# A change to a kernel

A Trainium2 kernel in raw Bass. Each change is traced through the code before it is run; then its result is given, and at the end why.

## The inputs

From the reference program:

~~~python
D_MODEL = 1024
BATCH = 1
SEQ = 256
DEPTH = 2
HEAD_DIM = 64
ROPE_THETA = 10000.0
RMS_EPS = 1e-6
ATTN_HEADS = 8
ATTN_WIDTH = ATTN_HEADS * HEAD_DIM
MOBA_BLOCK = 256
MOBA_TOPK = 3
MOBA_QUERY_CHUNK = 16
NEG_INF = -1e30
CONV_WIDTH = 512
CONV_GROUPS = 8
CONV_KERNEL = 3
RET_HEADS = 4
RET_QK_WIDTH = RET_HEADS * HEAD_DIM
RET_V_DIM = 2 * HEAD_DIM
RET_V_WIDTH = RET_HEADS * RET_V_DIM
RET_CHUNK = 128
N_BRANCHES = 3
IN_PROJ_WIDTH = 3 * ATTN_WIDTH + 3 * CONV_WIDTH + 2 * RET_QK_WIDTH + 2 * RET_V_WIDTH + N_BRANCHES * D_MODEL
D_FF = 3584
N_EXPERTS = 8
TOP_K = 2
D_FF_EXPERT = 3584
N_DENSE = (DEPTH + 1) // 2
N_MOE = DEPTH // 2
kernel_name = "hybrid_moba_shortconv_retention_moe_block"
_drawn_inputs = setup_inputs
def setup_inputs(seed: int = 0) -> dict:
    key = jax.random.key(seed)
    ks = jax.random.split(key, 20)
    f32 = jnp.float32
    def nrm(k, shape, scale):
        return jax.random.normal(k, shape, f32) * scale
    def gain(k, shape):
        return 1.0 + 0.02 * jax.random.normal(k, shape, f32)
    return {
        "x": nrm(ks[0], (BATCH, SEQ, D_MODEL), 1.0),
        "mix_norm_w": gain(ks[1], (DEPTH, D_MODEL)),
        "w_in": nrm(ks[2], (DEPTH, D_MODEL, IN_PROJ_WIDTH), D_MODEL ** -0.5),
        "conv_w": nrm(ks[3], (DEPTH, CONV_KERNEL, CONV_WIDTH), CONV_KERNEL ** -0.5),
        "conv_b": nrm(ks[4], (DEPTH, CONV_WIDTH), 0.01),
        "ret_norm_w": gain(ks[5], (DEPTH, RET_V_WIDTH)),
        "w_br_attn": nrm(ks[6], (DEPTH, ATTN_WIDTH, D_MODEL), ATTN_WIDTH ** -0.5),
        "w_br_conv": nrm(ks[7], (DEPTH, CONV_WIDTH, D_MODEL), CONV_WIDTH ** -0.5),
        "w_br_ret": nrm(ks[8], (DEPTH, RET_V_WIDTH, D_MODEL), RET_V_WIDTH ** -0.5),
        "w_out": nrm(ks[9], (DEPTH, D_MODEL, D_MODEL), D_MODEL ** -0.5),
        "ffn_norm_w": gain(ks[10], (DEPTH, D_MODEL)),
        "dense_w_gate": nrm(ks[11], (N_DENSE, D_MODEL, D_FF), D_MODEL ** -0.5),
        "dense_w_up": nrm(ks[12], (N_DENSE, D_MODEL, D_FF), D_MODEL ** -0.5),
        "dense_w_down": nrm(ks[13], (N_DENSE, D_FF, D_MODEL), D_FF ** -0.5),
        "moe_router": nrm(ks[14], (N_MOE, D_MODEL, N_EXPERTS), D_MODEL ** -0.5),
        "moe_w_gate": nrm(ks[15], (N_MOE, N_EXPERTS, D_MODEL, D_FF_EXPERT), D_MODEL ** -0.5),
        "moe_w_up": nrm(ks[16], (N_MOE, N_EXPERTS, D_MODEL, D_FF_EXPERT), D_MODEL ** -0.5),
        "moe_w_down": nrm(ks[17], (N_MOE, N_EXPERTS, D_FF_EXPERT, D_MODEL), D_FF_EXPERT ** -0.5),
        "final_norm_w": gain(ks[18], (D_MODEL,)),
    }
def setup_inputs(seed=0):
    import zlib
    import numpy as np
    out = dict(_drawn_inputs(seed))
    spreads = {}
    factors = {}
    for name, (base, spread) in spreads.items():
        noise = np.random.default_rng([zlib.crc32(name.encode()), seed]).standard_normal(out[name].shape)
        drawn = base * np.exp(spread * noise) if base else spread * noise
        out[name] = __import__('jax').numpy.asarray(drawn.astype(out[name].dtype))
    for name, factor in factors.items():
        out[name] = (out[name] * factor).astype(out[name].dtype)
    return out
~~~

## The kernel

This version passes the check below. Parts that the changes do not touch are left out, as marked.

~~~python
from contextlib import ExitStack
import numpy as np
import concourse.bass as bass
from concourse import mybir
F32 = mybir.dt.float32
F32R = mybir.dt.float32r
BF16 = mybir.dt.bfloat16
I32 = mybir.dt.int32
U32 = mybir.dt.uint32
ALU = mybir.AluOpType
ACT = mybir.ActivationFunctionType
AX_X = mybir.AxisListType.X
P = 128
DEPTH = 2
SEQ = 256
D = 1024
KT = D // P
# ... lines 18 to 22 left out
BT = BR_W // P
FF = 3584
FCH = FF // 512
NEXP = 8
# ... lines 27 to 32 stand in the diff
BR_ATTN, BR_CONV, BR_RET, OUT_PROJ = 22, 28, 32, 36
CONST_PARTS = (("ident", 128), ("cos", 128), ("sin", 128), ("decay", 512), ("xi", 256), ("zeta", 4),
               ("iota", 128), ("before", 128), ("ones", 128), ("pick", 640))
CONST_AT = {}
# ... lines 37 to 40 left out
def shape_constants():
    c = np.zeros((P, CONST_W), np.float32)
    def put(name, a):
        lo, hi = CONST_AT[name]
        c[:a.shape[0], lo:hi] = a
# ... lines 46 to 62 left out
    put("before", np.triu(np.ones((P, P)), 1))
# ... lines 64 to 70 left out
    def __init__(self, sem, per_layer=0):
        self.sem, self.per_layer = sem, per_layer
    def wait(self, eng, k, layer=0):
# ... lines 74 to 76 left out
        self.sem, self.eng, self.n = sem, eng, 0
# ... lines 78 to 81 left out
def hybrid_trunk_kernel(nc, x, mix_norm_w, w_in, conv_w, conv_b, ret_norm_w, w_br_attn, w_br_conv,
# ... lines 83 to 86 left out
    with ctx:
        at = [(nc.sbuf_base + 31) // 32 * 32]
        def place(name, shape, dt):
            size = int(np.prod(shape[1:])) * (2 if dt == BF16 else 4)
            t = nc.alloc_sbuf_tensor_at(name, shape, dt, offset=at[0])
            at[0] += (size + 31) // 32 * 32
            return t
        raw = place("raw", [P, RAW, UNIT], F32)
        w_hi = place("w_hi", [P, SPLIT, UNIT], F32R)
        w_lo = place("w_lo", [P, SPLIT, UNIT], F32R)
        res = place("res", [P, 2, D], F32)
        wide = place("wide", [P, 2, D], F32)
# ... lines 99 to 101 left out
        norm_w = place("norm_w", [5, D], F32)
# ... lines 103 to 106 left out
        router = place("router", [P, KT, NEXP], F32)
        rt = place("rt", [P, KT, 2 * NEXP], F32R)
# ... lines 109 to 132 left out
        assert at[0] <= nc.sbuf_usable_end, at[0]
        gates = nc.alloc_sbuf_tensor_at("gates", [P, 2, D], F32, offset=gates_at)
        ret_o = nc.alloc_sbuf_tensor_at("ret_o", [P, 2, BR_W], F32, offset=v_at)
# ... lines 136 to 141 left out
        dn_act = place("dn_act", [P, 2, 512], F32)
        dn_sil = place("dn_sil", [P, 2, 512], F32)
        dnT_hi = place("dnT_hi", [P, 4, SEQ], F32R)
        dnT_lo = place("dnT_lo", [P, 4, SEQ], F32R)
        at[0] = after_xT
        tok_hi = place("tok_hi", [P, 2, D], F32R)
        tok_lo = place("tok_lo", [P, 2, D], F32R)
        ex_hi = place("ex_hi", [P, KT, P], F32R)
# ... lines 150 to 161 stand in the diff
        top_f = place("top_f", [P, 2, NEXP], F32)
        first = place("first", [P, 2, NEXP], F32)
        second = place("second", [P, 2, NEXP], F32)
        chosen = place("chosen", [P, 2, NEXP], F32)
        share = place("share", [P, 2, NEXP], F32)
        slot_of = place("slot_of", [P, 2, NEXP], F32)
# ... lines 168 to 174 stand in the diff
            return cst[0:rows, lo:hi]
        ident = const("ident")
        def sem(name):
            return ctx.enter_context(nc.semaphore(name))
        def signal(name, per_layer=0):
            return Signal(sem(name), per_layer)
        x_in = [sem("x_in0"), sem("x_in1")]
        first_norm_w_in = sem("first_norm_w_in")
        norm_w_in = sem("norm_w_in")
# ... lines 184 to 189 stand in the diff
        spare_set = sem("spare_set")
        zeros_set = sem("zeros_set")
        pads_set = sem("pads_set")
        masks_cast = sem("masks_cast")
# ... lines 194 to 198 left out
        sq_summed = sem("sq_summed")
        root_ready = sem("root_ready")
        norm_w_ps = sem("norm_w_ps")
        normed = sem("normed")
# ... lines 203 to 210 stand in the diff
        qT_ready = signal("qT_ready", 1)
        kT_ready = signal("kT_ready", 1)
        scores_ps = signal("scores_ps", 2)
        max_ready = signal("max_ready", 2)
# ... lines 215 to 241 left out
        gate_ready = signal("gate_ready", 6)
        merged = signal("merged", 6)
        mergedT_ps = signal("mergedT_ps", 4)
# ... lines 245 to 256 stand in the diff
        tok_hi_ready = sem("tok_hi_ready")
        tok_lo_ready = sem("tok_lo_ready")
        router_hi = sem("router_hi")
# ... lines 260 to 271 left out
        gathered_ps = sem("gathered_ps")
        ex_hi_ready = sem("ex_hi_ready")
        ex_lo_ready = sem("ex_lo_ready")
# ... lines 275 to 281 stand in the diff
        out_stored = sem("out_stored")
        MIX0 = (0, MIX_UNITS + FFN_UNITS)
        DENSE0 = MIX_UNITS
        MOE0 = 2 * MIX_UNITS + FFN_UNITS
# ... lines 286 to 301 stand in the diff
        def _(sp):
            for t in range(2):
# ... lines 304 to 315 stand in the diff
                return w[bass.ds(row, 2 * P), :].rearrange("(k p) n -> p k n", p=P)
            def load_mixer(layer):
                n = MIX0[layer]
                for c, chunk in enumerate(CHUNKS):
                    if layer == 0 and c == 1:
                        sp.dma_start(chan_rows[0:8, :], ret_norm_w.rearrange("l (c p) -> (l c) p", p=P)).then_inc(params_in, 16)
                        sp.dma_start(chan_rows[8:32, :], conv_w.rearrange("l j (c p) -> (l j c) p", p=P))\
                                .then_inc(params_in, 16)
                        sp.dma_start(chan_rows[32:40, :], conv_b.rearrange("l (c p) -> (l c) p", p=P)).then_inc(params_in, 16)
                        sp.dma_start(probs[:, 0, :], masks).then_inc(params_in, 16)
                        sp.dma_start(router[:], moe_router[0].rearrange("(k p) e -> p k e", p=P)).then_inc(params_in, 16)
                    for half in range(2):
                        load(n, wide_unit(w_in[layer], half * 512, chunk * 512))
                        n += 1
                    if c in (10, 12, 13):
                        w = {10: w_br_attn, 12: w_br_conv, 13: w_br_ret}[c]
                        for h in range(2):
                            load(n, deep_unit(w[layer], h * 2 * P))
                            n += 1
                for h in range(4):
                    load(n, deep_unit(w_out[layer], h * 2 * P))
                    n += 1
            load_mixer(0)
            gate, up, down = dense_w_gate[0], dense_w_up[0], dense_w_down[0]
            for h in range(2):
                load(DENSE0 + h, wide_unit(gate, h * 512, 0))
            with sp.Fori(0, 6) as i:
                for h in range(2):
                    load(DENSE0 + 2 + h, wide_unit(up, h * 512, i * 512), i)
                for h in range(2):
                    load(DENSE0 + 4 + h, wide_unit(gate, h * 512, i * 512 + 512), i)
                for h in range(2):
                    load(DENSE0 + 6 + h, deep_unit(down, i * 512 + h * 2 * P), i)
            for h in range(2):
                load(DENSE0 + 38 + h, wide_unit(up, h * 512, (FCH - 1) * 512))
            for h in range(2):
                load(DENSE0 + 40 + h, deep_unit(down, (FCH - 1) * 512 + h * 2 * P))
            load_mixer(1)
# ... lines 354 to 380 stand in the diff
            sp.wait_ge(out_stored, 32)
        @block.gpsimd
        def _(pool):
# ... lines 384 to 387 left out
        def _(pe):
# ... lines 389 to 394 left out
            def wide_unit(j, x_hi, x_lo, kt0, banks, r=0):
                wait_split(pe, j, r)
                s = j % SPLIT
                for k in range(4):
                    cols = slice(k * 512, k * 512 + 512)
                    for t, bank in enumerate(banks):
                        tok = slice(t * P, t * P + P)
                        last = three(ps[:, bank, :], x_hi[:, kt0 + k, tok], x_lo[:, kt0 + k, tok],
                                     w_hi[:, s, cols], w_lo[:, s, cols],
                                     start=(kt0 == 0 and k == 0), stop=(kt0 == 4 and k == 3))
                last.then_inc(unit_used, 1)
            def deep_unit(j, x_hi, x_lo, kt0, banks, start, stop, r=0):
                wait_split(pe, j, r)
                s = j % SPLIT
                for k in range(2):
                    for t, pair in enumerate(banks):
                        tok = slice(t * P, t * P + P)
                        for half, bank in enumerate(pair):
                            cols = slice(k * 1024 + half * 512, k * 1024 + half * 512 + 512)
                            last = three(ps[:, bank, :], x_hi[:, kt0 + k, tok],
                                         x_lo[:, kt0 + k, tok], w_hi[:, s, cols], w_lo[:, s, cols],
                                         start=(start and k == 0), stop=(stop and k == 1))
                last.then_inc(unit_used, 1)
            def channel_unit(j, kt0, bank0):
                wait_split(pe, j, 0)
                s = j % SPLIT
                for k in range(4):
                    for cb in range(4):
                        cols = slice(k * 512 + cb * P, k * 512 + cb * P + P)
                        o = ps[:, bank0 + cb // 2, (cb % 2) * SEQ:(cb % 2) * SEQ + SEQ]
                        last = three(o, w_hi[:, s, cols], w_lo[:, s, cols], xT_hi[:, kt0 + k, :],
                                     xT_lo[:, kt0 + k, :], start=(kt0 == 0 and k == 0 and cb % 2 == 0),
                                     stop=(kt0 == 4 and k == 3))
                last.then_inc(unit_used, 1)
            SUMS, EX_SUMS = ((4, 5), (6, 7)), ((2, 3),)
            BRANCH = ((4, 6), (5, 7))
            def transpose(o, i):
                return nc.tensor.transpose(o, i, ident[0:i.shape[0], 0:i.shape[0]])
# ... lines 433 to 435 left out
            def deep_pair(j, x_hi, x_lo, kt0, banks, r=0):
                wait_split(pe, j + 1, r)
                for t, pair in enumerate(banks):
                    tok = slice(t * P, t * P + P)
                    for u in range(2):
                        s = (j + u) % SPLIT
# ... lines 442 to 447 left out
                        if t == 1:
                            last.then_inc(unit_used, 1)
# ... lines 450 to 464 left out
            def first_pair(q, j, banks):
# ... lines 466 to 474 left out
                if q:
                    pe.wait_ge(res_added, 2 * q)
# ... lines 477 to 486 left out
                half_products(0, 1).then_inc(unit_used, 1)
                half_products(1, 1).then_inc(unit_used, 1)
            def mixer(L):
# ... lines 490 to 604 left out
                for h in range(2):
                    deep_unit(base + BR_ATTN + h, yA_hi, yA_lo, 2 * h, BRANCH, h == 0, h == 1)
# ... lines 607 to 619 left out
                for h in range(2):
                    deep_unit(base + BR_CONV + h, yC_hi, yC_lo, 2 * h, BRANCH, h == 0, h == 1)
# ... lines 622 to 624 left out
                for h in range(2):
                    deep_unit(base + BR_RET + h, yA_hi, yA_lo, 2 * h, BRANCH, h == 0, h == 1)
# ... lines 627 to 635 left out
                wide_unit(n + 34, xT_hi, xT_lo, 0, [0, 1])
                turn_merged(0, 2)
                wide_unit(n + 35, xT_hi, xT_lo, 4, [0, 1])
# ... lines 639 to 641 left out
                deep_unit(base + OUT_PROJ, xT_hi, xT_lo, 0, sums, True, False)
                turn_merged(1, 0)
                deep_unit(base + OUT_PROJ + 1, xT_hi, xT_lo, 2, sums, False, False)
                mT_hi.wait(pe, 4, L)
                mT_lo.wait(pe, 4, L)
                norm_weights(2 * L + 1, [6, 7])
                deep_pair(base + OUT_PROJ + 2, xT_hi, xT_lo, 4, sums)
            def dense():
# ... lines 650 to 656 stand in the diff
                    last.then_inc(dnT_ps, 1)
                with pe.Fori(0, 6) as i:
                    for h in range(2):
                        wide_unit(DENSE0 + 2 + h, xT_hi, xT_lo, 4 * h, [2, 3], i)
                    pe.wait_ge(dn_silu, i + 1)
                    wide_unit(DENSE0 + 4, xT_hi, xT_lo, 0, [0, 1], i)
                    turn(i + 1)
                    wide_unit(DENSE0 + 5, xT_hi, xT_lo, 4, [0, 1], i)
                    pe.wait_ge(dnT_hi_ready, i + 1)
                    pe.wait_ge(dnT_lo_ready, i + 1)
                    for h in range(2):
                        deep_unit(DENSE0 + 6 + h, dnT_hi, dnT_lo, 2 * h, SUMS, False, False, i)
                for h in range(2):
                    wide_unit(DENSE0 + 38 + h, xT_hi, xT_lo, 4 * h, [2, 3])
                turn(FCH)
                norm_weights(2, [0, 1])
                pe.wait_ge(dnT_hi_ready, FCH)
                pe.wait_ge(dnT_lo_ready, FCH)
                deep_pair(DENSE0 + 40, dnT_hi, dnT_lo, 0, SUMS)
            def route():
                pe.wait_ge(router_lo, 1)
                turn_normed(3, 0)
                pe.wait_ge(res_added, 6)
                for t in range(2):
                    pe.wait_ge(xT_lo_ready, 14 + 2 * t)
                    tok = slice(t * P, t * P + P)
                    for k in range(KT):
                        mm(ps[:, 0, 2 * t * NEXP:2 * (t + 1) * NEXP], xT_hi[:, k, tok],
                           rt[:, k, :], start=(k == 0), stop=False, skip_group_check=True)
                        last = mm(ps[:, 0, 2 * t * NEXP:(2 * t + 1) * NEXP], xT_lo[:, k, tok],
                                  rt[:, k, 0:NEXP], start=False, stop=(k == KT - 1), skip_group_check=True)
# ... lines 688 to 691 left out
                mm(ps[:, 7, 0:8], const("before"), chosen[:, 0, :], start=True, stop=True)
                mm(ps[:, 7, 8:16], const("ones"), chosen[:, 0, :], start=True, stop=False)
                mm(ps[:, 7, 8:16], const("before"), chosen[:, 1, :], start=False, stop=True).then_inc(places_ps, 1)
# ... lines 695 to 705 left out
            def experts(base, done):
                gather(done + 1)
                for h in range(2):
                    pe.wait_ge(ex_lo_ready, 2 * done + h + 1)
                    wide_unit(base + h, ex_hi, ex_lo, 4 * h, [0])
                def expert(e, last_one):
                    r = e * FCH
# ... lines 713 to 719 stand in the diff
                        last = mm(ps[:, 7, SEQ:SEQ + 1], put_in[:, t, :].bitcast(F32),
                                  share[:, t, bass.ds(e, 1)], start=(t == 0), stop=(t == 1))
# ... lines 722 to 728 stand in the diff
                    with pe.Fori(0, 6) as i:
                        v = r + i
                        pe.wait_ge(ex_silu, f + i + 1)
                        for h in range(2):
                            wide_unit(base + 4 + h, ex_hi, ex_lo, 4 * h, [0], v)
                        turn(f + i + 1)
                        for h in range(2):
                            wide_unit(base + 6 + h, ex_hi, ex_lo, 4 * h, [1], v)
                        pe.wait_ge(exT_lo_ready, f + i + 1)
                        for h in range(2):
                            deep_unit(base + 8 + h, exT_hi, exT_lo, 2 * h, EX_SUMS, False, False, v)
                    turn(f + FCH)
                    if not last_one:
                        gather(e + (done + 2))
                    pe.wait_ge(exT_lo_ready, f + FCH)
                    for h in range(2):
                        deep_unit(base + 40 + h, exT_hi, exT_lo, 2 * h, EX_SUMS, False, h == 1, r)
                    if not last_one:
                        pe.wait_ge(ex_lo_ready, e * 2 + (2 * done + 4))
                        for h in range(2):
                            wide_unit(base + FFN_UNITS + h, ex_hi, ex_lo, 4 * h, [0], r)
                    pe.wait_ge(ey_lo_ready, e + (done + 1))
                    pe.wait_ge(put_back_ready, e + (done + 1))
                    for t in range(2):
                        for half in range(2):
                            o, cols = ps[:, 4 + 2 * t + half, :], slice(half * 512, half * 512 + 512)
                            mm(o, put_back[:, t * P:t * P + P], ey_hi[:, cols], start=True, stop=False)
                            last = mm(o, put_back[:, t * P:t * P + P], ey_lo[:, cols], start=False, stop=True)
                        last.then_inc(back_ps, 1)
                with pe.Fori(0, NEXP - 1) as e:
                    expert(e, False)
                expert(NEXP - 1, True)
# ... lines 761 to 770 left out
            experts(MOE0, 0)
            pe.wait_ge(routed, 1)
            flag = pe.value_load(crowded[0:1, 0:1], min_val=0, max_val=1)
            with pe.If(flag > 0):
                experts(CROWD0, NEXP)
            norm_weights(4, [0, 1])
        @block.scalar
        def _(act):
# ... lines 779 to 785 left out
            def root(t):
                chain(run(wide[:, t, :], res[:, t, :], ACT.Square, accum_out=stat[:, t:t + 1]))
                run(stat[:, 2 + t:3 + t], stat[:, t:t + 1], ACT.Sqrt, scale=1.0 / D, bias=EPS)\
# ... lines 789 to 797 left out
            def cross(q, n):
                split_hi(act, n)
                ready_root(q)
                act.wait_ge(res_added, 2 * q - 1)
# ... lines 802 to 804 left out
                act.wait_ge(res_added, 2 * q)
# ... lines 806 to 809 left out
            def mixer(L):
# ... lines 811 to 832 left out
                def turn_merged(half, bank0):
                    for t in range(2):
                        mergedT_ps.wait(act, 2 * half + t + 1, L)
                        run(xT_hi[:, 4 * half:4 * half + 4, t * P:t * P + P],
                            ps[:, bank0 + t, :].rearrange("p (k t) -> p k t", k=4), ACT.Copy).then_inc(mT_hi.sem, 1)
                for m in range(3, MIX_UNITS):
                    act.wait_ge(unit_used, base + m - 2)
                    if m == 4 and L == 0:
                        act.wait_ge(params_in, 16 * 5)
                        run(msk[:], probs[:, 0, :], ACT.Copy).then_inc(masks_cast, 1)
                    if m == 8:
                        run(v_attn[:], ps[:, 0:2, :], ACT.Copy).then_inc(v_copied.sem, 1)
                        qkT_ps.wait(act, 1, L)
                        run(qT[:].rearrange("p c t -> p (c t)"), ps[:, 4:6, :].rearrange("p b n -> p (b n)"),
                            ACT.Copy).then_inc(qT_ready.sem, 1)
                    if m == 10:
                        exps(0)
                    if m == 12:
                        run(v_ret[:], ps[:, 0:2, :], ACT.Copy).then_inc(v_copied.sem, 1)
                    if m == 13:
                        turn_probs(0)
                    if m == 14:
                        run(conv_c.rearrange("p c t -> p (c t)"), ps[:, 2:4, :].rearrange("p b n -> p (b n)"),
                            ACT.Copy).then_inc(conv_c_copied.sem, 1)
# ... lines 857 to 860 left out
                    if m == 18:
                        turn_attention(1)
                        ret_qkT_ps.wait(act, 1, L)
                        run(rqT[:].rearrange("p c t -> p (c t)"), ps[:, 5, :], ACT.Copy).then_inc(rqT_ready.sem, 1)
                        conv_y_ready.wait(act, 1, L)
                        run(yC_hi[:], conv, ACT.Copy).then_inc(conv_hi.sem, 1)
# ... lines 867 to 879 left out
                    if m == 26:
                        ret_yT_ps.wait(act, 1, L)
                        for c in range(BT):
                            last = run(yA_hi[:, c, :], ps[:, c // 2, (c % 2) * SEQ:(c % 2) * SEQ + SEQ], ACT.Copy,
# ... lines 884 to 901 left out
                    split_hi(act, base + m)
            def dense():
                def silu(n):
                    run(dn_sil[:], ps[:, 0:2, :], ACT.Silu).then_inc(dn_silu, 1)
                def turn(i):
                    act.wait_ge(dnT_ps, i)
                    run(dnT_hi[:].rearrange("p k (t n) -> p t k n", t=2),
                        ps[:, 2:4, :].rearrange("p t (k n) -> p t k n", k=4), ACT.Copy).then_inc(dnT_hi_ready, 1)
                split_hi(act, DENSE0 + 3)
                act.wait_ge(unit_used, DENSE0 + 2)
                silu(0)
                split_hi(act, DENSE0 + 4)
                with act.Fori(0, 6) as i:
                    split_hi(act, DENSE0 + 5, i)
                    split_hi(act, DENSE0 + 6, i)
                    turn(i + 1)
                    split_hi(act, DENSE0 + 7, i)
                    act.wait_ge(unit_used, i * RAW + (DENSE0 + 6))
                    silu(i + 1)
                    for j in (8, 9, 10):
                        split_hi(act, DENSE0 + j, i)
                split_hi(act, DENSE0 + 41)
                turn(FCH)
            def experts(base, done):
                def take_gathered(n):
                    for half in range(2):
                        act.wait_ge(gathered_ps, n + half)
                        run(ex_hi[:, 4 * half:4 * half + 4, :],
                            ps[:, 5 + half, :].rearrange("p (k t) -> p k t", k=4), ACT.Copy).then_inc(ex_hi_ready, 1)
                def expert(e, last_one):
                    r = e * FCH
# ... lines 933 to 959 stand in the diff
                        split_hi(act, base + 43, r)
                    else:
                        ready_root(4 + done // NEXP)
                    act.wait_ge(unit_used, r * RAW + (base + FFN_UNITS))
                    act.wait_ge(slot_w_ready, e + (done + 1))
                    run(ey_hi[:], ps[:, 2:4, :].rearrange("p b n -> p (b n)"), ACT.Copy, scale=slot_w[:, 0:1])\
# ... lines 966 to 975 stand in the diff
            act.wait_ge(spare_set, 1)
            ready_root(0)
            for t in range(2):
# ... lines 979 to 981 left out
            split_hi(act, 0)
            turn_normed(0, 1)
            split_hi(act, 1)
            split_hi(act, 2)
# ... lines 986 to 988 left out
            cross(2, MIX0[1])
            mixer(1)
            run(rt[:, :, 0:NEXP], router[:], ACT.Copy).then_inc(router_hi, 1)
            cross(3, MOE0)
            for t in range(2):
                act.wait_ge(normed, 7 + t)
                run(tok_hi[:, t, :], wide[:, t, :], ACT.Copy).then_inc(tok_hi_ready, 1)
            act.wait_ge(gap_ready, 1)
            run(prob[:, 2:4], prob[:, 0:2], ACT.Exp).then_inc(gap_exp, 1)
            split_hi(act, MOE0 + 2)
            experts(MOE0, 0)
            act.wait_ge(routed, 1)
            flag = act.value_load(crowded[0:1, 0:1], min_val=0, max_val=1)
            with act.If(flag > 0):
                experts(CROWD0, NEXP)
# ... lines 1004 to 1007 left out
        def _(dve):
            chain = Chain(vector_chain, dve)
            v = nc.vector
            def rsqrt(o, root, sum_sq, scale, tmp):
                chain(v.reciprocal(o, root))
                chain(v.tensor_scalar(tmp, sum_sq, -0.5 * scale, -0.5 * EPS, ALU.mult, ALU.add))
                chain(v.tensor_tensor(tmp, tmp, o, ALU.mult))
                chain(v.tensor_tensor(tmp, tmp, o, ALU.mult))
                chain(v.scalar_tensor_tensor(o, tmp, 1.5, o, ALU.add, ALU.mult))
            def normalise_tile(q, t, weights):
                dve.wait_ge(root_ready, 2 * q + t + 1)
                rsqrt(stat[:, 4 + t:5 + t], stat[:, 2 + t:3 + t], stat[:, t:t + 1], 1.0 / D, stat[:, 6 + t:7 + t])
                dve.wait_ge(norm_w_ps, q + 1)
                two = lambda a: a.rearrange("p (b n) -> p b n", b=2)
                v.scalar_tensor_tensor(two(wide[:, t, :]), two(res[:, t, :]), stat[:, 4 + t:5 + t], weights,
                                       ALU.mult, ALU.mult).then_inc(normed if q < 4 else out_ready, 1)
# ... lines 1024 to 1030 left out
            def cross(q, n, sums, weights):
                def add_residual(t):
                    two = res[:, t, :].rearrange("p (b n) -> p b n", b=2)
                    v.tensor_tensor(two, two, sums[t], ALU.add).then_inc(res_added, 1)
                split_lo(dve, n)
# ... lines 1036 to 1038 left out
                dve.wait_ge(unit_used, n)
# ... lines 1040 to 1047 left out
            def mixer(L):
# ... lines 1049 to 1093 left out
                def merge(b, half):
# ... lines 1095 to 1098 left out
                    if b == 0:
                        v.tensor_tensor(m, y, g, ALU.mult).then_inc(merged.sem, 1)
# ... lines 1101 to 1109 left out
                for m in range(3, MIX_UNITS):
                    dve.wait_ge(unit_used, base + m - 2)
# ... lines 1112 to 1134 left out
                    if m == 16:
# ... lines 1136 to 1143 left out
                        for c in range(BT):
                            last = v.scalar_tensor_tensor(conv[:, c, :], uT[:, c, 1:SEQ + 1], w(1, c),
                                                          conv[:, c, :], ALU.mult, ALU.add)
                        chain(last)
                        for c in range(BT):
                            last = v.scalar_tensor_tensor(conv[:, c, :], uT[:, c, 0:SEQ], w(0, c),
                                                          conv[:, c, :], ALU.mult, ALU.add)
# ... lines 1151 to 1153 left out
                    if m == 18:
                        conv_u_ready.wait(dve, 1, L)
                        v.tensor_tensor(conv, conv, ps[:, 2:4, :].rearrange("p b (c t) -> p (b c) t", c=2),
                                        ALU.mult).then_inc(conv_y_ready.sem, 1)
                        turn_attention(1)
                        v.tensor_tensor(kzeta[:].rearrange("p (h d) -> p h d", h=RET_HEADS),
                                        ret_qk[:, 0, SEQ:2 * SEQ].rearrange("p (h d) -> p h d", h=RET_HEADS),
                                        const("zeta").unsqueeze(2).to_broadcast([P, RET_HEADS, HEAD]), ALU.mult)
# ... lines 1162 to 1164 left out
                        v.tensor_tensor(rqxT[:], rqT[:, :, P:SEQ], const("xi").rearrange("p (c t) -> p c t", c=2),
                                        ALU.mult).then_inc(rkT_ready.sem, 1)
# ... lines 1167 to 1169 left out
                    if m == 20:
                        ret_scores_ps.wait(dve, 1, L)
                        v.tensor_copy(state[:], ps[:, 7, 0:2 * P])
                        v.tensor_tensor(decayed.rearrange("p (t n) -> p t n", t=2), ps[:, 5:7, :],
                                        const("decay").unsqueeze(1).to_broadcast([P, 2, 512]), ALU.mult)\
# ... lines 1175 to 1179 left out
                    if m == 23:
# ... lines 1181 to 1183 left out
                        chain(v.tensor_tensor(ret_o[:].rearrange("p t (h d) -> p (t h) d", d=P),
                                              ps[:, 5:7, :].rearrange("p t (h d) -> p (t h) d", d=P),
                                              stat[:, 48:56].unsqueeze(2).to_broadcast([P, 8, P]), ALU.mult))
                        v.tensor_tensor(ret_o[:], ret_o[:], ret_gate[:], ALU.mult).then_inc(ret_y_ready.sem, 1)
                    if m == 26:
# ... lines 1189 to 1191 left out
                        for c in range(BT):
                            last = v.scalar_tensor_tensor(
                                yA_lo[:, c, :], ps[:, c // 2, (c % 2) * SEQ:(c % 2) * SEQ + SEQ],
                                chan[:, L * BT + c:L * BT + c + 1], yA_hi[:, c, :].bitcast(F32),
                                ALU.mult, ALU.subtract)
# ... lines 1197 to 1205 left out
                        merge(2, 1)
                    if m == 39:
                        turn_merged(1, 0)
                    split_lo(dve, base + m)
# ... lines 1210 to 1216 stand in the diff
                        tok = slice(t * P, t * P + P)
                        last = v.tensor_tensor(dnT_lo[:, :, tok],
                                               ps[:, 2 + t, :].rearrange("p (k n) -> p k n", k=4),
                                               dnT_hi[:, :, tok].bitcast(F32), ALU.subtract)
                    last.then_inc(dnT_lo_ready, 1)
                split_lo(dve, DENSE0 + 3)
                split_lo(dve, DENSE0 + 4)
                with dve.Fori(0, 6) as i:
                    split_lo(dve, DENSE0 + 5, i)
                    dve.wait_ge(unit_used, i * RAW + (DENSE0 + 4))
                    activate(i + 1)
                    split_lo(dve, DENSE0 + 6, i)
                    turn(i + 1)
                    for j in (7, 8, 9, 10):
                        split_lo(dve, DENSE0 + j, i)
                split_lo(dve, DENSE0 + 41)
                dve.wait_ge(unit_used, DENSE0 + 40)
                activate(FCH)
                turn(FCH)
# ... lines 1236 to 1240 left out
            def route():
                split_lo(dve, MOE0 + 1)
# ... lines 1243 to 1247 left out
                parts = ps[:, 0, 0:4 * NEXP].rearrange("p (t h e) -> p t h e", t=2, h=2)
# ... lines 1249 to 1255 left out
                eight = const("iota")[:, 0:NEXP]
                for t in range(2):
                    v.tensor_scalar(first[:, t, :], eight, top_f[:, t, 0:1], None, ALU.is_equal)
                    chain(v.tensor_scalar(second[:, t, :], eight, top_f[:, t, 1:2], None, ALU.is_equal))
                v.tensor_tensor(chosen[:], first[:], second[:], ALU.add).then_inc(chosen_ready, 1)
# ... lines 1261 to 1263 left out
                chain(v.tensor_tensor(prob[:, 6:8], prob[:, 2:4], prob[:, 4:6], ALU.mult))
                for t in range(2):
                    chain(v.tensor_scalar(share[:, t, :], first[:, t, :], prob[:, 4 + t:5 + t], None, ALU.mult))
                    chain(v.scalar_tensor_tensor(share[:, t, :], second[:, t, :], prob[:, 6 + t:7 + t],
                                                 share[:, t, :], ALU.mult, ALU.add))
# ... lines 1269 to 1271 left out
                chain(v.scalar_tensor_tensor(mine, ps[:, 7, 0:16].rearrange("p (t e) -> p t e", t=2), 1.0,
                                             chosen[:], ALU.add, ALU.mult))
# ... lines 1274 to 1278 left out
                split_lo(dve, MOE0 + 2)
            def experts(base, done):
# ... lines 1281 to 1287 left out
                def expert(e, last_one):
                    r = e * FCH
                    f = r + done * FCH
# ... lines 1291 to 1297 stand in the diff
                                        exT_hi[:].bitcast(F32), ALU.subtract).then_inc(exT_lo_ready, 1)
                    split_lo(dve, base + 4, r)
                    split_lo(dve, base + 5, r)
                    activate(f + 1, r * RAW + (base + 4))
                    dve.wait_ge(put_back_ready, e + (done + 1))
# ... lines 1303 to 1309 stand in the diff
                        turn(f + i + 1)
# ... lines 1311 to 1319 stand in the diff
                        split_lo(dve, base + 43, r)
                    dve.wait_ge(ey_hi_ready, e + (done + 1))
                    v.scalar_tensor_tensor(ey_lo[:], ps[:, 2:4, :].rearrange("p b n -> p (b n)"), slot_w[:, 0:1],
                                           ey_hi[:].bitcast(F32), ALU.mult, ALU.subtract).then_inc(ey_lo_ready, 1)
                    if not last_one:
                        split_lo(dve, base + 44, r)
                        split_lo(dve, base + 45, r)
                    for t in range(2):
# ... lines 1328 to 1334 stand in the diff
                        split_lo(dve, base + j)
                take_gathered(2 * done)
                split_lo(dve, base + 3)
                with dve.Fori(0, NEXP - 1) as e:
                    expert(e, False)
                expert(NEXP - 1, True)
# ... lines 1341 to 1345 left out
            split_lo(dve, 0)
            turn_normed(0, 1)
            split_lo(dve, 1)
            split_lo(dve, 2)
# ... lines 1350 to 1356 left out
            cross(2, MIX0[1], down_sums, low_weights)
            mixer(1)
            dve.wait_ge(router_hi, 1)
            v.tensor_tensor(rt[:, :, NEXP:2 * NEXP], router[:], rt[:, :, 0:NEXP].bitcast(F32), ALU.subtract)\
                .then_inc(router_lo, 1)
            cross(3, MOE0, out_proj_sums, ps[:, 6:8, :])
            route()
            dve.wait_ge(routed, 1)
            flag = dve.value_load(crowded[0:1, 0:1], min_val=0, max_val=1)
# ... lines 1366 to 1375 stand in the diff
                finish(4 * NEXP)
            with dve.Else():
                finish(2 * NEXP)
# ... lines 1379 to 1383 left out
def kernel(**inputs):
# ... lines 1385 to 1391 left out
    for name, a in [(n, inputs[n]) for n in _INS] + [("consts", consts), ("masks", masks)]:
        a = _np.ascontiguousarray(a)
        arrays[f"in_{name}_dram"] = a
        args.append(nc.dram_tensor(f"in_{name}_dram", a.shape, _mybir.dt.from_np(a.dtype), kind="ExternalInput").ap())
    args.append(nc.dram_tensor("out_0_dram", (1, SEQ, D), F32, kind="ExternalOutput").ap())
# ... lines 1397 to 1399 left out
~~~

## The check

Each version is built for the chip and then run in the instruction-level simulator with its race detector on. The run must end, and the outputs must be finite and agree with the reference within bounds. A version can fail by a data race, a semaphore race, a deadlock, NaN or inf, wrong values, a read of memory that it has not written, or a refusal by the build. The simulator fills memory that was never written with NaN and refuses most reads of bytes that still belong to an earlier tile.

## Change 1, to the kernel above

~~~diff
--- before.py
+++ after.py
@@ -27,6 +27,7 @@
 UNIT = 2048
 RAW = 6
 SPLIT = 3
+EARLY = 4
 MIX_UNITS = 40
 FFN_UNITS = 6 * FCH
 CHUNKS = (0, 1, 2, 6, 7, 4, 5, 3, 8, 9, 10, 11, 12, 13, 14)
@@ -150,12 +151,6 @@
         ex_lo = place("ex_lo", [P, KT, P], F32R)
         put_in = place("put_in", [P, 2, P], F32R)
         put_back = place("put_back", [P, SEQ], F32R)
-        ex_act = place("ex_act", [P, 512], F32)
-        ex_sil = place("ex_sil", [P, 512], F32)
-        exT_hi = place("exT_hi", [P, 4, P], F32R)
-        exT_lo = place("exT_lo", [P, 4, P], F32R)
-        ey_hi = place("ey_hi", [P, D], F32R)
-        ey_lo = place("ey_lo", [P, D], F32R)
         logits = place("logits", [P, 2, NEXP], F32)
         top = place("top", [P, 2, NEXP], F32)
         top_at = place("top_at", [P, 2, NEXP], U32)
@@ -168,7 +163,15 @@
         prob = place("prob", [P, 8], F32)
         slot_w = place("slot_w", [P, 1], F32)
         crowded = place("crowded", [P, 1], I32)
+        ex_act = place("ex_act", [P, 512], F32)
+        ex_sil = place("ex_sil", [P, 512], F32)
+        exT_hi = place("exT_hi", [P, 4, P], F32R)
+        exT_lo = place("exT_lo", [P, 4, P], F32R)
+        ey_hi = place("ey_hi", [P, D], F32R)
+        ey_lo = place("ey_lo", [P, D], F32R)
         assert at[0] <= nc.sbuf_usable_end, at[0]
+        early_at = (nc.sbuf_usable_end - EARLY * UNIT * 4) // 32 * 32
+        early = nc.alloc_sbuf_tensor_at("early", [P, EARLY, UNIT], F32, offset=early_at)
         ps = ctx.enter_context(nc.psum_tensor("ps", [P, 8, 512], F32))
         def const(name, rows=P):
             lo, hi = CONST_AT[name]
@@ -184,6 +187,7 @@
         consts_in = sem("consts_in")
         params_in = sem("params_in")
         landed = [sem(f"landed{i}") for i in range(RAW)]
+        early_in = [sem(f"early_in{i}") for i in range(EARLY)]
         hi_ready = sem("hi_ready")
         lo_ready = sem("lo_ready")
         unit_used = sem("unit_used")
@@ -203,8 +207,8 @@
         normed_ps = sem("normed_ps")
         xT_hi_ready = sem("xT_hi_ready")
         xT_lo_ready = sem("xT_lo_ready")
+        res_added = sem("res_added")
         tile0_summed = sem("tile0_summed")
-        res_added = sem("res_added")
         rope_done = signal("rope_done", 3)
         v_copied = signal("v_copied", 2)
         qkT_ps = signal("qkT_ps", 1)
@@ -245,12 +249,11 @@
         mT_hi = signal("mT_hi", 4)
         mT_lo = signal("mT_lo", 4)
         dn_silu = sem("dn_silu")
-        dn_ready = sem("dn_ready")
+        hidden_ready = sem("hidden_ready")
         dnT_ps = sem("dnT_ps")
         dnT_hi_ready = sem("dnT_hi_ready")
         dnT_lo_ready = sem("dnT_lo_ready")
         ex_silu = sem("ex_silu")
-        ex_ready = sem("ex_ready")
         exT_ps = sem("exT_ps")
         exT_hi_ready = sem("exT_hi_ready")
         exT_lo_ready = sem("exT_lo_ready")
@@ -275,7 +278,6 @@
         ey_hi_ready = sem("ey_hi_ready")
         ey_lo_ready = sem("ey_lo_ready")
         back_ps = sem("back_ps")
-        ex_added = sem("ex_added")
         slots_moved = sem("slots_moved")
         res_final = sem("res_final")
         out_ready = sem("out_ready")
@@ -286,16 +288,22 @@
         CROWD0 = MOE0 + NEXP * FFN_UNITS
         def wait_split(eng, j, r):
             eng.wait_ge(lo_ready, r * RAW + (j + 1))
+        def source(j):
+            if MOE0 <= j < MOE0 + EARLY:
+                return early[:, j - MOE0, :], early_in[j - MOE0], 1
+            passed = int(j >= MOE0 + EARLY and (j - MOE0) % RAW < EARLY)
+            return raw[:, j % RAW, :], landed[j % RAW], j // RAW + 1 - passed
         def split_hi(act, j, r=0):
-            act.wait_ge(landed[j % RAW], r * 16 + (j // RAW + 1) * 16)
+            unit, arrived, count = source(j)
+            act.wait_ge(arrived, r * 16 + count * 16)
             if j >= SPLIT:
                 act.wait_ge(unit_used, r * RAW + (j - SPLIT + 1))
-            nc.scalar.activation(w_hi[:, j % SPLIT, :], raw[:, j % RAW, :], ACT.Copy).then_inc(hi_ready, 1)
+            nc.scalar.activation(w_hi[:, j % SPLIT, :], unit, ACT.Copy).then_inc(hi_ready, 1)
         def split_lo(dve, j, r=0):
             dve.wait_ge(hi_ready, r * RAW + (j + 1))
             if j >= SPLIT:
                 dve.wait_ge(unit_used, r * RAW + (j - SPLIT + 1))
-            nc.vector.tensor_tensor(w_lo[:, j % SPLIT, :], raw[:, j % RAW, :],
+            nc.vector.tensor_tensor(w_lo[:, j % SPLIT, :], source(j)[0],
                                     w_hi[:, j % SPLIT, :].bitcast(F32), ALU.subtract).then_inc(lo_ready, 1)
         block = ctx.enter_context(nc.Block())
         @block.sync
@@ -304,12 +312,12 @@
                 sp.dma_start(res[:, t, :], x[0, t * P:(t + 1) * P, :]).then_inc(x_in[t], 16)
             pick = CONST_AT["pick"][0]
             sp.dma_start(cst[:, 0:pick], consts[:, 0:pick]).then_inc(consts_in, 16)
-            def load(j, src, r=0):
-                if j >= RAW:
+            def load(j, src, r=0, behind_early=False):
+                unit, arrived, _ = source(j)
+                passed_over = behind_early and MOE0 + RAW <= j < MOE0 + RAW + EARLY
+                if j >= RAW and not MOE0 <= j < MOE0 + EARLY and not passed_over:
                     sp.wait_ge(lo_ready, r * RAW + (j - RAW + 1))
-                shape = src.shape
-                dst = raw[:, j % RAW, :].rearrange("p (k n) -> p k n", n=shape[-1])
-                sp.dma_start(dst, src).then_inc(landed[j % RAW], 16)
+                sp.dma_start(unit.rearrange("p (k n) -> p k n", n=src.shape[-1]), src).then_inc(arrived, 16)
             def wide_unit(w, k_half, col):
                 return w[bass.ds(k_half, 512), bass.ds(col, 512)].rearrange("(k p) n -> p k n", p=P)
             def deep_unit(w, row):
@@ -354,27 +362,35 @@
             gate = moe_w_gate[0].rearrange("e k f -> (e k) f")
             up = moe_w_up[0].rearrange("e k f -> (e k) f")
             down = moe_w_down[0].rearrange("e f d -> (e f) d")
-            def load_experts(base):
-                with sp.Fori(0, NEXP) as e:
+            def load_expert(e, base, r0, first=False):
+                if first:
+                    sp.wait_ge(unit_used, MIX0[1] + BR_RET + 2)
+                for h in range(2):
+                    load(base + h, wide_unit(gate, e * D + h * 512, 0), r0)
+                for h in range(2):
+                    load(base + 2 + h, wide_unit(up, e * D + h * 512, 0), r0)
+                def step(i, behind_early=False):
+                    r = r0 + i
                     for h in range(2):
-                        load(base + h, wide_unit(gate, e * D + h * 512, 0), e * FCH)
+                        load(base + 4 + h, wide_unit(gate, e * D + h * 512, i * 512 + 512), r, behind_early)
                     for h in range(2):
-                        load(base + 2 + h, wide_unit(up, e * D + h * 512, 0), e * FCH)
-                    with sp.Fori(0, 6) as i:
-                        r = e * FCH + i
-                        for h in range(2):
-                            load(base + 4 + h, wide_unit(gate, e * D + h * 512, i * 512 + 512), r)
-                        for h in range(2):
-                            load(base + 6 + h, wide_unit(up, e * D + h * 512, i * 512 + 512), r)
-                        for h in range(2):
-                            load(base + 8 + h, deep_unit(down, e * FF + i * 512 + h * 2 * P), r)
+                        load(base + 6 + h, wide_unit(up, e * D + h * 512, i * 512 + 512), r, behind_early)
                     for h in range(2):
-                        load(base + 40 + h, deep_unit(down, e * FF + ((FCH - 1) * 512 + h * 2 * P)), e * FCH)
-            load_experts(MOE0)
+                        load(base + 8 + h, deep_unit(down, e * FF + i * 512 + h * 2 * P), r, behind_early)
+                if first:
+                    step(0, behind_early=True)
+                with sp.Fori(int(first), FCH - 1) as i:
+                    step(i)
+                for h in range(2):
+                    load(base + 40 + h, deep_unit(down, e * FF + ((FCH - 1) * 512 + h * 2 * P)), r0)
+            load_expert(0, MOE0, 0, first=True)
+            with sp.Fori(0, NEXP - 1) as before:
+                load_expert(before + 1, MOE0 + FFN_UNITS, before * FCH)
             sp.wait_ge(routed, 1)
             flag = sp.value_load(crowded[0:1, 0:1], min_val=0, max_val=1)
             with sp.If(flag > 0):
-                load_experts(CROWD0)
+                with sp.Fori(0, NEXP) as e:
+                    load_expert(e, CROWD0, e * FCH)
             for t in range(2):
                 sp.wait_ge(out_ready, t + 1)
                 sp.dma_start(out[0, t * P:(t + 1) * P, :], wide[:, t, :]).then_inc(out_stored, 16)
@@ -650,7 +666,7 @@
                 first_pair(1, DENSE0, [0, 1])
                 open_sums(range(4, 8))
                 def turn(i):
-                    pe.wait_ge(dn_ready, i)
+                    pe.wait_ge(hidden_ready, i)
                     for k in range(4):
                         for t in range(2):
                             last = transpose(ps[:, 2 + t, k * P:k * P + P], dn_act[:, t, k * P:k * P + P])
@@ -713,7 +729,7 @@
                     f = r + done * FCH
                     for h in range(2):
                         wide_unit(base + 2 + h, ex_hi, ex_lo, 4 * h, [1], r)
-                    pe.wait_ge(ex_added, e * 2 + 2 * done)
+                    pe.wait_ge(res_added, e * 2 + (2 * done + 6))
                     for t in range(2):
                         transpose(ps[:, 7, t * P:t * P + P], put_in[:, t, :].bitcast(F32))
                     for t in range(2):
@@ -722,7 +738,7 @@
                     last.then_inc(put_back_ps, 1)
                     open_sums([2, 3])
                     def turn(n):
-                        pe.wait_ge(ex_ready, n)
+                        pe.wait_ge(hidden_ready, n + FCH)
                         for k in range(4):
                             last = transpose(ps[:, 4, k * P:k * P + P], ex_act[:, k * P:k * P + P])
                         last.then_inc(exT_ps, 1)
@@ -933,27 +949,32 @@
                     f = r + done * FCH
                     def silu(n, unit):
                         act.wait_ge(unit_used, unit)
-                        act.wait_ge(ex_ready, n)
+                        act.wait_ge(hidden_ready, n + FCH)
                         run(ex_sil[:], ps[:, 0, :], ACT.Silu).then_inc(ex_silu, 1)
                     def turn(n):
                         act.wait_ge(exT_ps, n)
                         run(exT_hi[:], ps[:, 4, :].rearrange("p (k t) -> p k t", k=4), ACT.Copy)\
                             .then_inc(exT_hi_ready, 1)
-                    split_hi(act, base + 3, r)
                     silu(f, r * RAW + (base + 2))
                     for j in (4, 5):
                         split_hi(act, base + j, r)
                     act.wait_ge(put_back_ps, e + (done + 1))
                     run(put_back[:], ps[:, 7, 0:SEQ], ACT.Copy).then_inc(put_back_ready, 1)
-                    with act.Fori(0, 6) as i:
+                    def step(i, splits=(8, 9, 10, 11)):
                         v = r + i
                         split_hi(act, base + 6, v)
                         split_hi(act, base + 7, v)
                         turn(f + i + 1)
                         silu(f + i + 1, v * RAW + (base + 6))
-                        for j in (8, 9, 10, 11):
+                        for j in splits:
                             split_hi(act, base + j, v)
+                    with act.Fori(0, FCH - 1 - last_one) as i:
+                        step(i)
+                    if last_one:
+                        step(FCH - 2, (8, 9, 10))
                     turn(f + FCH)
+                    if last_one:
+                        split_hi(act, base + 41, r)
                     if not last_one:
                         split_hi(act, base + 42, r)
                         take_gathered(e * 2 + (2 * done + 3))
@@ -966,10 +987,12 @@
                         .then_inc(ey_hi_ready, 1)
                     if not last_one:
                         split_hi(act, base + 44, r)
+                        split_hi(act, base + 45, r)
                 if done:
                     for j in range(3):
                         split_hi(act, base + j)
                 take_gathered(2 * done + 1)
+                split_hi(act, base + 3)
                 with act.Fori(0, NEXP - 1) as e:
                     expert(e, False)
                 expert(NEXP - 1, True)
@@ -1210,7 +1233,7 @@
             def dense():
                 def activate(i):
                     dve.wait_ge(dn_silu, i)
-                    v.tensor_tensor(dn_act[:], dn_sil[:], ps[:, 2:4, :], ALU.mult).then_inc(dn_ready, 1)
+                    v.tensor_tensor(dn_act[:], dn_sil[:], ps[:, 2:4, :], ALU.mult).then_inc(hidden_ready, 1)
                 def turn(i):
                     dve.wait_ge(dnT_hi_ready, i)
                     for t in range(2):
@@ -1291,7 +1314,7 @@
                     def activate(n, unit):
                         dve.wait_ge(unit_used, unit)
                         dve.wait_ge(ex_silu, n)
-                        v.tensor_tensor(ex_act[:], ex_sil[:], ps[:, 1, :], ALU.mult).then_inc(ex_ready, 1)
+                        v.tensor_tensor(ex_act[:], ex_sil[:], ps[:, 1, :], ALU.mult).then_inc(hidden_ready, 1)
                     def turn(n):
                         dve.wait_ge(exT_hi_ready, n)
                         v.tensor_tensor(exT_lo[:], ps[:, 4, :].rearrange("p (k t) -> p k t", k=4),
@@ -1303,7 +1326,7 @@
                     v.tensor_copy(slot_w[:], ps[:, 7, SEQ:SEQ + 1]).then_inc(slot_w_ready, 1)
                     if not last_one:
                         one_hot(e + 1)
-                    with dve.Fori(0, 6) as i:
+                    def step(i, splits=(10, 11)):
                         w = r + i
                         split_lo(dve, base + 6, w)
                         split_lo(dve, base + 7, w)
@@ -1311,9 +1334,15 @@
                         split_lo(dve, base + 8, w)
                         split_lo(dve, base + 9, w)
                         activate(f + i + 2, w * RAW + (base + 8))
-                        split_lo(dve, base + 10, w)
-                        split_lo(dve, base + 11, w)
+                        for j in splits:
+                            split_lo(dve, base + j, w)
+                    with dve.Fori(0, FCH - 1 - last_one) as i:
+                        step(i)
+                    if last_one:
+                        step(FCH - 2, (10,))
                     turn(f + FCH)
+                    if last_one:
+                        split_lo(dve, base + 41, r)
                     if not last_one:
                         split_lo(dve, base + 42, r)
                         take_gathered(e * 2 + (2 * done + 2))
@@ -1328,7 +1357,7 @@
                         dve.wait_ge(back_ps, e * 2 + (2 * done + t + 1))
                         v.tensor_tensor(res[:, t, :], res[:, t, :],
                                         ps[:, 4 + 2 * t:6 + 2 * t, :].rearrange("p b n -> p (b n)"), ALU.add)\
-                            .then_inc(ex_added, 1)
+                            .then_inc(res_added, 1)
                 if done:
                     one_hot(0)
                     for j in range(3):
@@ -1366,10 +1395,10 @@
             experts(MOE0, 0)
             def finish(n):
                 for t in range(2):
-                    dve.wait_ge(ex_added, n - 1 + t)
+                    dve.wait_ge(res_added, n + 5 + t)
                     v.memset(stat[:, 8 + t:9 + t], 0.0).then_inc(res_final, 1)
             with dve.If(flag > 0):
-                dve.wait_ge(ex_added, 2 * NEXP)
+                dve.wait_ge(res_added, 6 + 2 * NEXP)
                 v.tensor_scalar(slot_of[:], slot_of[:], -float(P), None, ALU.add).then_inc(slots_moved, 1)
                 dve.wait_ge(slots_moved, 1)
                 experts(CROWD0, NEXP)
~~~

### Trace

1. Hunks, in order.
- `EARLY = 4` is new.
- `ex_act`, `ex_sil`, `exT_hi`, `exT_lo`, `ey_hi`, `ey_lo` move to the end of the expert overlay.
- `early`, 4 x 8192 bytes per partition, is aliased onto the top of SBUF, with four `early_in` semaphores.
- `res_added` absorbs `ex_added`; `hidden_ready` absorbs `dn_ready` and `ex_ready`.
- `source(j)` picks buffer, semaphore and count for both splits and `load`.
- SP peels expert 0 and its first step.
- PE's waits take the offsets +6 and +FCH.
- ACT moves `base + 3` out of the expert loop and adds `base + 45` at its end; both ACT and DVE peel the last expert's final step.
- `finish` waits with +6.

2. Constants: `MIX0[1]` = 40 + 42 = 82 and `MOE0` = 80 + 42 = 122. `122 % 6` = 2, so units 122 to 125, formerly in raw slots 2 to 5, now use `early`. Are later landing counts right? Unit 126, slot 0: (126-122)%6 = 4, `passed` = 0, count 22; slot 0 carried 0, 6, ..., 126, which is 22 loads. Unit 128, slot 2: `passed` = 1, count 21; loads 2, ..., 116 are 20, and 128 is the 21st. Unit 134 is written as j=128, r=1, giving 22. Expert 1 starts at 164, slot 2: 28-1 = 27; the old numbering would give 28 and one was skipped. Each expert adds 42/6 = 7 per slot, which is `r0 = before * FCH`. CROWD0 = 458, also slot 2, and 336%6 = 0 gives `passed` = 1. The counts agree.

3. Can a raw slot be overwritten while still in use? Units 126 and 127 wait for `lo_ready` 121 and 122. Units 128 to 131 have no wait (`passed_over`), but SP issues them after those waits; their slots last held 116 to 119, whose low parts are complete at 120. At i=1, `load(base + 6, ..., r=1)` with the flag false waits 6 + 128 - 5 = 129, so unit 128 is split. Loop `sp.Fori(int(first), FCH - 1)` runs 1 to 5. Expert 1's first load waits 159, whose unit 158 was that slot's previous occupant. Closed by program order on SP.

4. Could SP's new `wait_ge(unit_used, MIX0[1] + BR_RET + 2)` stall? The value is 116. Units up to 121 were all issued by `load_mixer(1)` before it, and unit 121's own wait is `lo_ready` 116. The consumers of units 114 and 115 need nothing that SP issues later, so the wait is met.

5. Which bytes does `early` cover? From `after_xT` the overlay places tok_hi 8192, tok_lo 8192, ex_hi 4096, ex_lo 4096, put_in 1024, put_back 1024, small tensors of under 1 KiB, then the moved group of 16384. That is over 42 KiB, all at or below `sbuf_usable_end`. With slack s below the end, ex_act sits at early offset 16 KiB - s, ex_sil at 18 KiB - s, exT_hi at 20 KiB - s, ey_hi at 24 KiB - s. tok_hi lies wholly below `early`; tok_lo can reach only early[0]; ex_hi to the small tensors reach only early[0] and early[1].

6. Does ACT's first `silu` overwrite a unit that DVE still reads? `silu(0, ...)` waits for `unit_used` 124, so units 122 and 123 are used, but DVE may still be in `split_lo(125)`, reading early[3]. ex_sil ends at 20 KiB - s at the highest, inside early[2] or lower, so it cannot touch early[3], which begins at 24 KiB. Early[2]: DVE ends `route()` with `split_lo(dve, MOE0 + 2)`, before `take_gathered(2 * done)`. PE waits on `ex_lo_ready` before unit 122, and silu waits on that unit's use. VectorE's queue is strict FIFO, and the Trainium skill's VectorE page says the next op does not start until the pipe empties, apart from a tail visibility effect that concerns written data; several ops and two semaphore hops follow here. The read of early[2] precedes the write.

7. exT_hi ends at 22 KiB - s, again below early[3], and is later. ex_act is written by DVE after its own `split_lo(base + 3)` and behind `activate`'s wait for `unit_used` base + 4, which PE reaches only after `lo_ready` shows that split done. ey_hi and ey_lo can reach early[3], but ey_hi waits for 42 units used. tok_lo, logits and the small tensors are first needed in the route: early[0]'s split is in `cross(3, MOE0, ...)`, early[1]'s is DVE's first line of `route()`. ACT's take_gathered into ex_hi depends on one-hots built after that. The exact writer lines of tok_lo are left out.

8. What mixer tensors lie under `early` when its DMAs start? After unit 115, the last retention products have consumed yA. Gates, merged sums and mT remain live; mT is in xT, below `after_xT`, while `gates_at` is in left-out lines. That point stays open; the printed threshold 116 is placed exactly at the end of the branch operands.

9. Semaphores. Crosses 1 to 3 add two increments each to `res_added`, 6 in all; PE waits 6 at e=0, 8 at e=1, 20 at e=7. `finish(16)` waits 21 and 22; 6 + 16 = 22. `hidden_ready` has 7 from dense; `silu(f)` at e=0 waits 7, at e=1 waits 14. PE's `turn(1)` waits 8. All increments to each come from DVE alone, in order. No old name remains in printed lines.

10. ACT order. `take_gathered(1)` precedes `split_hi(base + 3)`, which needs unit 122 used; PE needs ex_lo, which DVE makes before its `split_lo(base + 3)`. No cycle. `split_hi(base + 45, r)` needs unit base+42 used, which PE does before waiting for ey_lo; DVE has 43 low-split before ey_lo and 45 after. On the next trip ACT starts at silu, with unit 3 already split. For e = 0 to 6 this supplies experts 1 to 7 exactly once.

11. Peeling: for the last expert `act.Fori(0, 5)`, then i=5 with splits 38, 39, 40, then `turn(f + FCH)`, then 41. PE's turn 7 follows deep units 38 and 39 and needs `activate(f+7)`, which DVE performs before unit 40. PE's unit 41 follows that turn, so splitting 41 afterwards is enough. For the earlier experts 41 is split inside the sixth trip, needing only unit 38 used. `6 - False` is 6 and `6 - True` is 5, plain integers.

12. Legality: `early[:, k, :]` is F32 in SBUF, like `raw`; ACT and DVE read it, and `rearrange` on 2048 elements gives (4, 512) or (2, 1024). The start is 32-byte aligned and the end does not exceed the usable end.

13. Forecast: no fault was reached. The riskiest access is the early DMA over old mixer bytes, held by the wait for 116 but not fully checkable; next is ex_sil over early[2], closed by `split_lo(dve, MOE0 + 2)` preceding the gather. If something fails, it would be a race on overlaid bytes. A pass is expected.

Verdict before the run: it passes the check (chance of passing: 77 in 100).

### Result

The version passed the check.

## Why change 1 passed

A near version failed with a data race:

~~~text
RaceCondition: Single-core race (core 0)
WRITE(raw_49) without proper synchronization with prior op READ(raw_49) which is DVE instruction #430, but this WRITE is only synchronized with DVE instructions through #425. The current op is SDMA packets on HWDGE queue of SP (qSPDynamicHW) engines 0,1,2,3,4,5,6,7,8,9,10,11,12,13,14,15 (#142 on engine 0).
Prior Instruction I-7002 : DVE TensorTensor wait:S[unit_used]>=R[DVE_tmp_6999] out=[dt.float32r@w_lo_51_set+4096:[[6144, 128], [1, 2048]]] in=[dt.float32@raw_49_set+4096:[[12288, 128], [1, 2048]], dt.float32@w_hi_50_set+4096:[[6144, 128], [1, 2048]]] op=AluOpType.subtract  update:S[lo_ready]++1
[cut]
~~~

From that version to this one:

~~~diff
--- before.py
+++ after.py
@@ -313,9 +313,8 @@
             pick = CONST_AT["pick"][0]
             sp.dma_start(cst[:, 0:pick], consts[:, 0:pick]).then_inc(consts_in, 16)
-            def load(j, src, r=0):
+            def load(j, src, r=0, behind_early=False):
                 unit, arrived, _ = source(j)
-                if MOE0 + RAW <= j < MOE0 + RAW + EARLY :
-                    pass
-                elif j >= RAW and not MOE0 <= j < MOE0 + EARLY:
+                passed_over = behind_early and MOE0 + RAW <= j < MOE0 + RAW + EARLY
+                if j >= RAW and not MOE0 <= j < MOE0 + EARLY and not passed_over:
                     sp.wait_ge(lo_ready, r * RAW + (j - RAW + 1))
                 sp.dma_start(unit.rearrange("p (k n) -> p k n", n=src.shape[-1]), src).then_inc(arrived, 16)
@@ -371,14 +370,14 @@
                 for h in range(2):
                     load(base + 2 + h, wide_unit(up, e * D + h * 512, 0), r0)
-                def step(i):
+                def step(i, behind_early=False):
                     r = r0 + i
                     for h in range(2):
-                        load(base + 4 + h, wide_unit(gate, e * D + h * 512, i * 512 + 512), r)
+                        load(base + 4 + h, wide_unit(gate, e * D + h * 512, i * 512 + 512), r, behind_early)
                     for h in range(2):
-                        load(base + 6 + h, wide_unit(up, e * D + h * 512, i * 512 + 512), r)
+                        load(base + 6 + h, wide_unit(up, e * D + h * 512, i * 512 + 512), r, behind_early)
                     for h in range(2):
-                        load(base + 8 + h, deep_unit(down, e * FF + i * 512 + h * 2 * P), r)
+                        load(base + 8 + h, deep_unit(down, e * FF + i * 512 + h * 2 * P), r, behind_early)
                 if first:
-                    step(0)
+                    step(0, behind_early=True)
                 with sp.Fori(int(first), FCH - 1) as i:
                     step(i)
~~~

The likeliest break is the exemption in `load`. Units 128 to 131 may skip the `lo_ready` wait only in step 0 of expert 0. Raw slots 2 to 5 then last held 116 to 119, because 122 to 125 went to `early`, and SP has already waited for `lo_ready` 122 before unit 127. `Fori(1, 6)` builds its body with the same j, 128 to 131, and a growing `r`, so a test on j alone also exempts every later trip. `behind_early` is true only in `step(0, behind_early=True)`; in the loop it is false, and j=128 with r=1 waits for 6 + 128 - 5 = 129, which means unit 128 is split.

The near version tested only j. On trip 1 the load into slot 2 (unit 134) ran with nothing newer than the wait for 128, which covers only unit 127's split. The message fits: an SP-queue write against a DVE subtract that reads `raw_49_set+4096` (slot 2 of 2048 elements) and writes `w_lo` slot 2. That is likely unit 128, since 128%6 and 128%3 are both 2; the message does not name the unit. The Trainium skill's DMA page says that DMA engines do not wait on semaphores and that the issuing sequencer waits before dispatch, so the `lo_ready` count that SP waits for before the load decides it. In the kernel before the change every j >= RAW waited, which protected the slot.

The trace in hindsight. The forecast was right. Step 3 decided it: it named the flag as false in the loop and computed 129 for j=128, r=1, the exact wait that the near version lost. One citation is false as stated. Step 6's "the next op does not start until the pipe empties" leaves out the same page's "A next op that is not held starts earlier"; the conclusion stands on DVE's order and the `ex_lo_ready` chain. The counts in steps 2, 4, 5, 9, 10 and 11 recompute. Step 8, on `gates_at`, and the `tok_lo` writer in step 7 rested on left-out lines. In the simulator the pass settles both: no race was found there. On a chip: not run.

To carry over. When some ring loads are exempted from their slot-free wait, check that the exemption depends on the trip and not only on a base index that a loop reuses with a runtime offset. Then find the last occupant of each exempted slot and the earlier wait on the same queue that covers it.
